# A change to a kernel

A Trainium2 kernel in raw Bass. Each change is traced through the code before it is run; then its result is given, and at the end why.

## The inputs

From the reference program:

~~~python
D_MODEL = 2048
BATCH = 1
SEQ = 256
DEPTH = 2
MIX_WIDTH = D_MODEL
RWKV_WIDTH = MIX_WIDTH // 2
RWKV_HEAD = 64
RWKV_HEADS = RWKV_WIDTH // RWKV_HEAD
DECAY_LORA = 64
ICLR_LORA = 64
VRES_LORA = 32
GATE_LORA = 128
ATTN_WIDTH = MIX_WIDTH - RWKV_WIDTH
ATTN_HEAD = 128
ATTN_HEADS = ATTN_WIDTH // ATTN_HEAD
MOBA_BLOCK = 256
MOBA_TOPK = 3
QUERY_CHUNK = 16
ROPE_THETA = 10000.0
D_FF = 4 * D_MODEL
NORM_EPS = 1e-6
LNX_EPS = 64e-5
N_SHIFT = 3 * RWKV_WIDTH + DECAY_LORA + ICLR_LORA + GATE_LORA
N_IN = N_SHIFT + 3 * ATTN_WIDTH
kernel_name = 'hybrid_rwkv7_moba_sandwich'
_drawn_inputs = setup_inputs
def setup_inputs(seed: int = 0) -> dict:
    key = jax.random.key(seed)
    ks = iter(jax.random.split(key, 32))
    nrm = lambda shape, scale: jax.random.normal(next(ks), shape, jnp.float32) * scale
    gain = lambda shape: 1.0 + nrm(shape, 0.05)
    unif = lambda shape: jax.random.uniform(next(ks), shape, jnp.float32)
    L, Lv, C = DEPTH, DEPTH - 1, RWKV_WIDTH
    return {
        'x': nrm((BATCH, SEQ, D_MODEL), 1.0),
        'norm_mix_pre': gain((L, D_MODEL)),
        'norm_mix_post': gain((L, D_MODEL)),
        'norm_mlp_pre': gain((L, D_MODEL)),
        'norm_mlp_post': gain((L, D_MODEL)),
        'w_in': nrm((L, D_MODEL, N_IN), D_MODEL ** -0.5),
        'w_in_vres': nrm((Lv, D_MODEL, VRES_LORA), D_MODEL ** -0.5),
        'shift_mu': unif((L, N_SHIFT)),
        'shift_mu_vres': unif((Lv, VRES_LORA)),
        'decay_w0': nrm((L, C), 0.5),
        'decay_w2': nrm((L, DECAY_LORA, C), 0.5 * DECAY_LORA ** -0.5),
        'iclr_a0': nrm((L, C), 0.5),
        'iclr_a2': nrm((L, ICLR_LORA, C), 0.5 * ICLR_LORA ** -0.5),
        'vres_v0': nrm((Lv, C), 0.5),
        'vres_v2': nrm((Lv, VRES_LORA, C), 0.5 * VRES_LORA ** -0.5),
        'gate_g2': nrm((L, GATE_LORA, C), GATE_LORA ** -0.5),
        'k_k': 0.85 + nrm((L, C), 0.05),
        'k_a': gain((L, C)),
        'r_k': nrm((L, RWKV_HEADS, RWKV_HEAD), 0.1),
        'lnx_gain': gain((L, C)),
        'lnx_bias': nrm((L, C), 0.01),
        'w_out': nrm((L, MIX_WIDTH, D_MODEL), MIX_WIDTH ** -0.5),
        'w_up': nrm((L, D_MODEL, D_FF), D_MODEL ** -0.5),
        'w_down': nrm((L, D_FF, D_MODEL), D_FF ** -0.5),
    }
def setup_inputs(seed=0):
    import zlib
    import numpy as np
    out = dict(_drawn_inputs(seed))
    spreads = {}
    factors = {'k_k': 4.206, 'lnx_bias': 5.364}
    for name, (base, spread) in spreads.items():
        noise = np.random.default_rng([zlib.crc32(name.encode()), seed]).standard_normal(out[name].shape)
        drawn = base * np.exp(spread * noise) if base else spread * noise
        out[name] = __import__('jax').numpy.asarray(drawn.astype(out[name].dtype))
    for name, factor in factors.items():
        out[name] = (out[name] * factor).astype(out[name].dtype)
    return out
~~~

## The kernel

This version passes the check below. Parts that the changes do not touch are left out, as marked.

~~~python
from contextlib import ExitStack
import numpy as np
import concourse.bass as bass
from concourse import mybir
F32 = mybir.dt.float32
F32R = mybir.dt.float32r
I8 = mybir.dt.uint8
ALU = mybir.AluOpType
ACT = mybir.ActivationFunctionType
AX = mybir.AxisListType
P = 128
SEQ = 256
D = 2048
DEPTH = 2
KT = D // P
C = 1024
HEAD = 64
PAIRS = C // P
N_SHIFT = 3 * C + 256
N_IN = N_SHIFT + 3 * C
FF = 4 * D
CHUNK = 64
NCH = SEQ // CHUNK
VRES = 32
DECAY_C = 0.5 * float(np.exp(-0.5))
SHIFT = DECAY_C * CHUNK
EPS = 1e-6
LNX_EPS = 64e-5
SCALE = P ** -0.5
LEVELS = 6
ROUND = 4
SK = 4
LEAD = 3
OUT_TILES = ((0, 1, 2, 3), (8, 9, 10, 11), (4, 5, 12, 13), (6, 7, 14, 15))
OUT_ORDER = ((0, 0), (0, 1), (0, 2), (1, 0), (1, 1), (1, 2), (0, 3), (1, 3))
MU, MU_V, W0, A0, V0, KK, KA, RK, LG, LB, NPRM = 0, 26, 27, 35, 43, 51, 59, 67, 75, 83, 91
HALF, HKA, OMKA, NKK, KK2, NDRV = 0, 24, 32, 40, 48, 56
C_ID, C_BLK, C_ONE, C_GRAM, C_CAUS, C_COS, C_SIN, C_SCAN, C_COL = 0, 128, 256, 384, 896, 1280, 1536, 1792, 2052
NCONST = C_COL + 4
def shape_constants():
    c = np.zeros((P, NCONST), np.float32)
    row, col = np.arange(P)[:, None], np.arange(P)[None, :]
# ... lines 43 to 66 left out
def trunk(nc, consts, levels, x, norm_mix_pre, norm_mix_post, norm_mlp_pre, norm_mlp_post, w_in, w_in_vres,
          shift_mu, shift_mu_vres, decay_w0, decay_w2, iclr_a0, iclr_a2, vres_v0, vres_v2,
          gate_g2, k_k, k_a, r_k, lnx_gain, lnx_bias, w_out, w_up, w_down, out):
    with ExitStack() as ctx:
        def sb(name, shape, dt=F32):
            return ctx.enter_context(nc.sbuf_tensor("b_" + name, shape, dt))
        def sem(name):
            return ctx.enter_context(nc.semaphore(name))
        bank = [ctx.enter_context(nc.psum_tensor(f"gemm_bank{i}", [P, 512], F32)) for i in range(4)]
        mb = [ctx.enter_context(nc.psum_tensor(f"mix_bank{i}", [P, 512], F32)) for i in range(4)]
# ... lines 77 to 85 left out
        prm = sb("prm", [P, 3, P])
        drv = sb("drv", [P, DEPTH, NDRV])
# ... lines 88 to 92 left out
        sh = sb("sh", [P, 3, SEQ])
        rn = sb("rn", [P, SEQ])
# ... lines 95 to 102 left out
        AR = sb("AR", [P, 2, 2, P])
# ... lines 104 to 106 left out
        AKV = sb("AKV", [P, 2, P])
        Rb = sb("Rb", [P, 2, P])
        U = sb("U", [P, 2, P])
# ... lines 110 to 112 left out
        yf = sb("yf", [P, SEQ])
        gs = sb("gs", [P, SEQ])
        small = sb("small", [P, 16])
        qr = sb("qr", [P, 2, SEQ])
        xs = sb("xs", [P, 2, SEQ])
        sm = sb("sm", [P, 384])
        vt = AKV
        Stmp = yf[:, 0:P]
        yof = yo[:, :, :].rearrange("p a b -> p (a b)")
        G = yof[:, 0:2048].rearrange("p (n g t) -> p n g t", n=4, g=4)
        TT = yof[:, 2048:3072].rearrange("p (n g t) -> p n g t", n=4, g=2)
        X = yof[:, 3072:3584].rearrange("p (n t) -> p n t", n=4)
        pt = yof[:, 3584:3968]
        ident = cst[:, C_ID:C_ID + P]
        blk = cst[:, C_BLK:C_BLK + P]
        ones = cst[:, C_ONE:C_ONE + P]
        col_shift, col_nshift = cst[:, C_COL:C_COL + 1], cst[:, C_COL + 1:C_COL + 2]
        col_eps, col_lnx = cst[:, C_COL + 2:C_COL + 3], cst[:, C_COL + 3:C_COL + 4]
# ... lines 131 to 148 left out
        sq_x, sum_x, root_x, inv_x, used_x = sem("sq_x"), sem("sum_x"), sem("root_x"), sem("inv_x"), sem("used_x")
        h_f, h_hi, h_ready = sem("h_f"), sem("h_hi"), sem("h_ready")
        out_turned, out_copied, stored = sem("out_turned"), sem("out_copied"), sem("stored")
        l_diff, l_shift, l_tanh, l_ready = sem("l_diff"), sem("l_shift"), sem("l_tanh"), sem("l_ready")
# ... lines 153 to 170 left out
        N_SLOTS = k
        def runs(l):
            return [(0, 4, False)] if l < DEPTH - 1 else [(0, 3, False), (3, 1, True)]
        def wait_alone(eng, semaphore, value):
            if not isinstance(value, int):
                value = eng.snap(eng.to_reg(value))
            eng.wait_ge(const_in, 48)
            eng.wait_ge(semaphore, value)
        def blocks(ap, lv, odd):
            dims = "p a" if len(ap.shape) == 3 else "p"
            ap = ap.rearrange(f"{dims} (n h b) -> {dims} n h b", h=2, b=1 << lv)
            return ap[:, :, :, odd, :] if dims == "p a" else ap[:, :, odd, :]
        def packed(ap, lv):
            dims = "p a" if len(ap.shape) == 3 else "p"
            return ap.rearrange(f"{dims} (n b) -> {dims} n b", b=1 << lv)
        def loop(eng, n, body):
            if n == 1:
                body(0)
            else:
                with eng.Fori(0, n) as i:
                    body(i)
# ... lines 192 to 194 left out
            def fetch(k, d, parts):
                r = k % ROUND
                if not (isinstance(d, int) and k + 4 * d < ROUND):
                    sp.wait_ge(hi_done, k + 4 * d - ROUND + 1)
                    sp.wait_ge(lo_done, k + 4 * d - ROUND + 1)
                for a, b, src in parts:
                    sp.dma_start(raw[r][:, :, a:b], src).then_inc(landed[r], 32 // len(parts))
            def view(w):
                return w.rearrange("(kt p) n -> p kt n", p=P)
            def pair_group(l, k, d, i, g):
                w = view(w_in[l])
                a, b = ((0, C), (2 * C, N_SHIFT), (N_SHIFT + C, N_SHIFT + 2 * C))[g]
                for j in range(4):
                    kts = slice(SK * j, SK * j + SK)
                    fetch(k + j, d, [(0, P, w[:, kts, bass.ds(a + i * P, P)]),
                                     (P, 2 * P, w[:, kts, bass.ds(b + i * P, P)])])
# ... lines 211 to 232 left out
                def turn(i):
                    pair_group(l, k + 8, i * 3, i, 2)
                    for g in range(2):
                        pair_group(l, k + 12 + 4 * g, i * 3, i + 1, g)
# ... lines 237 to 248 left out
                def turn(i):
                    for j in range(8):
                        fetch(k + 8 + j, i * 2, [(0, 256, w[:, SK * (j % 4):SK * (j % 4) + SK,
                                                            bass.ds(i * 512 + 512 + 256 * (j // 4), 256)])])
# ... lines 253 to 258 left out
                        def up_turn(i):
                            for j in range(8):
                                fetch(k + j, qq * 16 + i * 2,
                                      [(0, 256, up[:, SK * (j % 4):SK * (j % 4) + SK,
                                                   bass.ds(qq * D + i * 512 + 256 * (j // 4), 256)])])
                        loop(sp, 4, up_turn)
                        def down_turn(i):
                            for j in range(8):
                                fetch(k + 32 + j, qq * 16 + i * 2,
                                      [(0, 256, down[:, bass.ds(qq * KT + SK * (j % 4), SK),
                                                     bass.ds(i * 512 + 256 * (j // 4), 256)])])
# ... lines 270 to 299 left out
            def pair_weights(l, i):
                cols = bass.ds(i * P, P)
                pool.dma_start(lw[0:64, 0, :], decay_w2[l][:, cols]).then_inc(e["lw_in"], 16)
                pool.dma_start(lw[64:128, 0, :], iclr_a2[l][:, cols]).then_inc(e["lw_in"], 16)
                pool.dma_start(lw[:, 1, :], gate_g2[l][:, cols]).then_inc(e["lw_in"], 16)
                if l:
                    pool.dma_start(lw[0:VRES, 2, :], vres_v2[l - 1][:, cols]).then_inc(e["lw_in"], 16)
# ... lines 307 to 337 left out
        def _(pe):
# ... lines 339 to 354 left out
            def group(k, d, tiles, act, b0, made=None):
                if not (isinstance(tiles, int) and tiles <= 0):
                    pe.wait_ge(tile_out, tiles)
                for kt in range(KT):
                    if made is not None:
                        pe.wait_ge(h_ready, made + kt + 1)
                    tick(k + kt // SK, d, kt % SK, act, kt, b0, kt == 0, kt == KT - 1)
            def pair_ticks(a, b, k, d, tiles):
                for x in range(a, b):
                    g, kt = x // KT, x % KT
                    if kt == 0:
                        pe.wait_ge(tile_out, tiles + 2 * (g == 2))
                    tick(k + x // SK, d, x % SK, hT, kt, (2, 0, 2)[g], kt == 0, kt == KT - 1)
            def last_ticks(a, b, k, tiles):
                for x in range(a, b):
                    if x < KT:
                        pair_ticks(x, x + 1, k, 0, tiles)
                        continue
                    g, s = OUT_ORDER[(x - KT) // SK]
                    if x in (16, 28):
                        pe.wait_ge(tile_out, tiles + 2 * g)
                    tick(k + x // SK, 0, x % SK, mT, OUT_TILES[s][x % SK], 2 * g, x in (16, 28), x in (43, 47))
            def pre_norm(m, squares):
                for j in range(KT):
                    pe.wait_ge(squares, KT * m + j + 1)
                    mm(mb[0][:, 0:SEQ], ones, sh[:, j % 3, :], start=j == 0,
                       stop=j == KT - 1).then_inc(used_x if squares is sq_x else used_y, 1)
# ... lines 382 to 395 left out
                        j = 2 * b8 + q
                        m = turned(bk[:, 256 * q + P * u:256 * q + P * u + P], yx[:, u, P * j:P * j + P], ident)
                m.then_inc(x_turned, 1)
            def mixer(l, i, n, tiles, fill):
                V = n + 1
                pe.wait_ge(e["pair_done"], V)
                pe.wait_ge(e["kk_sq"], V)
                mm(mb[3][:, 0:SEQ], blk, rn[:, :], start=True, stop=True).then_inc(e["n2_sum"], 1)
                pe.wait_ge(e["lw_in"], 48 * n + 48 if l == 0 else 64 * n - 64)
                pe.wait_ge(l_shift, 2 + 3 * l)
                pe.wait_ge(l_tanh, 2 + 2 * l)
                pe.wait_ge(l_ready, 1 + l)
                mm(mb[0][:, 0:SEQ], lw[0:64, 0, :], lact[0:64, 0, :], start=True, stop=True).then_inc(e["lora_w"], 1)
                mm(mb[1][:, 0:SEQ], lw[64:P, 0, :], lact[64:P, 0, :], start=True, stop=True).then_inc(e["lora_a"], 1)
                mm(mb[2][:, 0:SEQ], lw[:, 1, :], lact[:, 1, :], start=True, stop=True).then_inc(e["lora_g"], 1)
                fill(3)
                pe.wait_ge(e["n2_root"], V)
                if l:
                    mm(mb[3][:, 0:SEQ], lw[0:VRES, 2, :], lact[0:VRES, 2, :], start=True,
                       stop=True).then_inc(e["lora_v"], 1)
                fill(5)
                pe.wait_ge(e["t1_ready"], V)
                if l:
                    pe.wait_ge(e["v_tanh"], V - PAIRS)
                mm(mb[3][:, SEQ:2 * SEQ], blk, t1[:, :], start=True, stop=True).then_inc(e["bonus_sum"], 1)
                fill(3)
                pe.wait_ge(e["w_tanh"], V)
                pe.wait_ge(e["a_tanh"], V)
                if l:
                    pe.wait_ge(e["v_ready"], V - PAIRS)
                pe.wait_ge(e["scaled"], 4 * n + 4)
                for u in range(2):
# ... lines 428 to 479 left out
                for c in range(NCH):
# ... lines 481 to 513 left out
                    if c == 0:
                        pe.wait_ge(e["roped"], V)
                        mm(mb[1][:, 0:P], qr[:, 0, 0:P], qr[:, 1, 0:P], start=True, stop=True)
                        mm(mb[1][:, P:3 * P], qr[:, 0, P:2 * P], qr[:, 1, :], start=True,
                           stop=True).then_inc(e["score_sum"], 1)
                    elif c < NCH - 1:
                        fill(1)
# ... lines 521 to 525 left out
                for j in range(3):
                    m = turned(mb[2][:, P * j:P * j + P], sm[:, P * j:P * j + P], ident)
                m.then_inc(e["p_turned"], 1)
                fill(2)
                pe.wait_ge(e["va_out"], V)
                pe.wait_ge(e["p_out"], V)
                mm(mb[1][:, 0:2 * P], vt[:, 0, :], pt[:, 0:2 * P], start=True, stop=False)
                mm(mb[1][:, P:2 * P], vt[:, 1, :], pt[:, 2 * P:3 * P], start=False, stop=True).then_inc(e["o_sum"], 1)
                fill(3)
                pe.wait_ge(e["y_norm"], V)
                for u in range(2):
                    m = turned(mb[0][:, P * u:P * u + P], yn[:, u, :], ident)
                m.then_inc(e["y_turned"], 1)
                fill(100)
            for l in range(DEPTH):
# ... lines 541 to 563 left out
                def filler(ticks, end):
                    at = [0]
                    def fill(m):
                        ticks(at[0], min(end, at[0] + m))
                        at[0] = min(end, at[0] + m)
                    return fill
                loop(pe, PAIRS - 1, lambda i: mixer(l, i, PAIRS * l + i, t + 4 + i * 6, filler(
                    lambda a, b: pair_ticks(a, b, k + 8, i * 3, t + 4 + i * 6), 48)))
                mixer(l, PAIRS - 1, PAIRS * l + PAIRS - 1, t + 46, filler(
                    lambda a, b: last_ticks(a, b, k + 92, t + 46), 40))
                pe.wait_ge(e["pair_done"], PAIRS * (l + 1) + 1)
                last_ticks(40, 48, k + 92, t + 46)
                k, t = start[l, "out"]
                def turn(i):
                    for g in range(2):
                        group(k + 8 + 4 * g, i * 2, t + 2 + 2 * g + i * 4, mT, 2 * g)
                loop(pe, 3, turn)
                def norms(m):
                    pre_norm(m, sq_y)
                    pe.wait_ge(root_y, m + 1)
# ... lines 584 to 589 left out
                        def up_turn(i):
                            for g in range(2):
                                group(k + 4 * g, qq * 16 + i * 2, t + 2 * g - 2 + qq * 32 + i * 4, hT, 2 * g,
                                      None if g else KT * (2 * l + 1))
                        loop(pe, 4, up_turn)
                        wait_alone(pe, tile_out, t + 16 + qq * 32)
                        def down_turn(i):
                            for g in range(2):
                                group(k + 32 + 4 * g, qq * 16 + i * 2, t + 16 + 2 * g - 2 + qq * 32 + i * 4, mT,
                                      2 * g)
# ... lines 600 to 612 left out
        def _(act):
            f = nc.scalar.activation
            def hi(k, d=0):
                if isinstance(d, int) and k + 4 * d >= N_SLOTS:
                    return
                r = k % ROUND
                act.wait_ge(landed[r], 32 * (k // ROUND + 1) + 32 * d)
                if not (isinstance(d, int) and k + 4 * d < ROUND):
                    act.wait_ge(slot_used, k + 4 * d - ROUND + 1)
                f(whi[r][:, :], raw[r][:, :, :].rearrange("p a b -> p (a b)"), ACT.Copy).then_inc(hi_done, 1)
            def halves(k, d, tiles, b0, n=2):
                act.wait_ge(slot_used, k + 4 * d + 1)
                if not (isinstance(tiles, int) and tiles <= 0):
                    act.wait_ge(tile_out, tiles)
                for b in range(n):
                    f(xl[:, b, :], bank[b0 + b][:, SEQ:2 * SEQ], ACT.Copy).then_inc(half_out, 1)
            def group(k, d, tiles, b0):
                for j in range(4):
                    hi(k + LEAD + j, d)
                halves(k + 3, d, tiles, b0)
            def squares(m, src, sem_in, n_in, sem_out, used):
                for j in range(KT):
                    act.wait_ge(sem_in, n_in + j + 1)
                    if KT * m + j >= 3:
                        act.wait_ge(used, KT * m + j - 2)
                    f(sh[:, j % 3, :], src[:, j, :], ACT.Square).then_inc(sem_out, 1)
            def x_norm(m):
                act.wait_ge(used_x, KT * (m + 1))
                f(t1[:, :], mb[0][:, 0:SEQ], ACT.Sqrt, bias=col_eps, scale=1.0 / D).then_inc(root_x, 1)
                for j in range(KT):
                    act.wait_ge(h_f, KT * m + j + 1)
                    f(hT[:, j, 0, :], yo[:, j, :], ACT.Copy).then_inc(h_hi, 1)
            def y_norm(m, tiles):
                act.wait_ge(tile_out, tiles)
                for j in range(KT):
                    if KT * m + j >= 3:
                        act.wait_ge(used_y, KT * m + j - 2)
                    if j < 3:
                        act.wait_ge(used_x, KT * (m + 1))
                    f(sh[:, j % 3, :], yo[:, j, :], ACT.Square).then_inc(sq_y, 1)
                act.wait_ge(used_y, KT * (m + 1))
                f(rn[:, :], mb[0][:, 0:SEQ], ACT.Sqrt, bias=col_eps, scale=1.0 / D).then_inc(root_y, 1)
            def mixer(l, i, n, tiles, step, finish):
                V = n + 1
                col = lambda c: prm[:, l, bass.ds(c + i, 1)]
                half = lambda c: drv[:, l, bass.ds(c + i, 1)]
                finish(-1)
                act.wait_ge(e["n2_sum"], V)
                f(rn[:, :], mb[3][:, 0:SEQ], ACT.Sqrt).then_inc(e["n2_root"], 1)
                act.wait_ge(e["lora_w"], V)
                f(eN[:, :, :].rearrange("p a b -> p (a b)"), mb[0][:, 0:SEQ], ACT.Tanh, bias=half(HALF),
                  scale=0.5).then_inc(e["w_tanh"], 1)
                act.wait_ge(e["lora_a"], V)
                f(ta[:, :], mb[1][:, 0:SEQ], ACT.Tanh, bias=half(HALF + 8), scale=0.5).then_inc(e["a_tanh"], 1)
                if l:
                    act.wait_ge(e["lora_v"], V - PAIRS)
                    f(kf[:, :], mb[3][:, 0:SEQ], ACT.Tanh, bias=half(HALF + 16), scale=0.5).then_inc(e["v_tanh"], 1)
                act.wait_ge(e["cum_ready"], V)
# ... lines 671 to 702 left out
                for c in range(NCH):
# ... lines 704 to 707 left out
                        step(7)
                    if c == 2:
                        finish(1)
                        step(8)
                    if c == 3:
                        act.wait_ge(e["nmax"], V)
                        for a, (x0, x1) in enumerate(((0, P), (P, 3 * P))):
                            f(sm[:, x0:x1], sm[:, x0:x1], ACT.Exp, bias=small[:, 10 + a:11 + a], scale=SCALE,
                              accum_out=small[:, 12 + a:13 + a]).then_inc(e["expd"], 1)
                act.wait_ge(e["va_turned"], V)
                f(vt[:, :, :].rearrange("p a b -> p (a b)"), mb[1][:, 0:256], ACT.Copy).then_inc(e["va_out"], 1)
                act.wait_ge(e["p_turned"], V)
                f(pt, mb[2][:, 0:384], ACT.Copy).then_inc(e["p_out"], 1)
                act.wait_ge(e["y_cen"], V)
                f(ysq[:, :, :], yn[:, :, :], ACT.Square).then_inc(e["y_sq"], 1)
                act.wait_ge(e["y_var"], V)
                f(small[:, 4:8], small[:, 4:8], ACT.Sqrt, bias=col_lnx, scale=1.0 / HEAD).then_inc(e["y_root"], 1)
                step(9)
                act.wait_ge(e["o_sum"], V)
                f(mT[:, bass.ds(PAIRS + i, 1), 0, :], mb[1][:, 0:256].unsqueeze(1), ACT.Copy).then_inc(e["o_hi"], 1)
                step(10)
                step(11)
                act.wait_ge(e["y_gated"], V)
                f(mT[:, bass.ds(i, 1), 0, :], yf[:, :].unsqueeze(1), ACT.Copy).then_inc(e["y_hi"], 1)
            act.wait_ge(const_in, 48)
            for j in range(LEAD):
# ... lines 734 to 739 left out
            for l in range(DEPTH):
# ... lines 741 to 755 left out
                def turn(i):
                    def finish(g):
                        halves(k + 11 + 4 * g, i * 3, t + 4 + 2 * g + i * 6, (2, 2, 0)[g + 1])
                    mixer(l, i, PAIRS * l + i, t + 4 + i * 6, lambda j: hi(k + 8 + j + LEAD, i * 3), finish)
                loop(act, PAIRS - 1, turn)
                def finish(g):
                    if g < 1:
                        halves(k + 95 + 4 * g, 0, t + 46 + 2 * g, 2)
                mixer(l, PAIRS - 1, PAIRS * l + PAIRS - 1, t + 46,
                      lambda j: hi(k + 92 + j + LEAD) if j < 10 else None, finish)
                k, t = start[l, "out"]
                for g in range(2):
                    hi(k + 6 + g + LEAD)
                    halves(k + 6 + g, 0, t + 2 * g, 2 * g)
                def turn(i):
                    for g in range(2):
                        group(k + 8 + 4 * g, i * 2, t + 4 + 2 * g + i * 4, 2 * g)
# ... lines 773 to 777 left out
                for q0, nq, last in runs(l):
                    def quarter(q):
                        qq = q + q0
                        def up_turn(i):
                            for g in range(2):
                                T = t + 2 * g + qq * 32 + i * 4
                                group(k + 4 * g, qq * 16 + i * 2, T, 2 * g)
                                for b in range(2):
                                    act.wait_ge(up_relu, 64 * l + 2 * g + b + 1 + qq * 16 + i * 4)
                                    f(mT[:, bass.ds(i * 4 + 2 * g + b, 1), 0, :],
                                      AR[:, b, :, :].rearrange("p a b -> p (a b)").unsqueeze(1),
                                      ACT.Copy).then_inc(up_hi, 1)
                        loop(act, 4, up_turn)
                        def down_turn(i):
                            for g in range(2):
                                group(k + 32 + 4 * g, qq * 16 + i * 2, t + 16 + 2 * g + qq * 32 + i * 4, 2 * g)
# ... lines 794 to 801 left out
        def _(dve):
            tt, ts, stt = nc.vector.tensor_tensor, nc.vector.tensor_scalar, nc.vector.scalar_tensor_tensor
            flat = lambda ap: ap.rearrange("p a b -> p (a b)")
            def lo(k, d=0):
                if isinstance(d, int) and k + 4 * d >= N_SLOTS:
                    return
                r = k % ROUND
                dve.wait_ge(hi_done, k + 4 * d + 1)
                tt(wlo[r][:, :], flat(raw[r][:, :, :]), whi[r][:, :].bitcast(F32), ALU.subtract).then_inc(lo_done, 1)
            def sums(tiles, b0, dest, n=2):
                for b in range(n):
                    dve.wait_ge(half_out, tiles + b + 1)
                    tt(dest(b), bank[b0 + b][:, 0:SEQ], xl[:, b, :], ALU.add).then_inc(tile_out, 1)
            def splits(k, d):
                for j in range(4):
                    lo(k + LEAD + j, d)
# ... lines 818 to 821 left out
                def rest(j):
                    dve.wait_ge(h_hi, KT * m + j + 1)
                    tt(hT[:, j, 1, :], yo[:, j, :], hT[:, j, 0, :].bitcast(F32), ALU.subtract).then_inc(h_ready, 1)
# ... lines 825 to 830 left out
            def y_norm(m, gain):
                dve.wait_ge(root_y, m + 1)
                nc.vector.reciprocal(rn[:, :], rn[:, :]).then_inc(inv_y, 1)
                dve.wait_ge(inv_y, m + 1)
                def add(j):
                    dve.wait_ge(scaled_y, KT * m + j + 1)
                    tt(xT[:, j, :], xT[:, j, :], yo[:, j, :], ALU.add).then_inc(step_y, 1)
                for j in range(KT):
                    stt(yo[:, j, :], yo[:, j, :], gain(j), rn[:, :], ALU.mult, ALU.mult).then_inc(scaled_y, 1)
                    if j:
                        add(j - 1)
                add(KT - 1)
                dve.wait_ge(step_y, KT * (m + 1))
            def gain(l, which):
                return lambda j: prm[:, 2, 64 * l + 16 * which + j:64 * l + 16 * which + j + 1]
            def mixer(l, i, n, tiles, step, finish):
                V = n + 1
                col = lambda c: prm[:, l, bass.ds(c + i, 1)]
                der = lambda c: drv[:, l, bass.ds(c + i, 1)]
                for m, j in enumerate((1, 0)):
                    dve.wait_ge(e["diffed"], 3 * n + m + 1)
                    stt(sh[:, j, :], dsh[:, j, :], col(MU + PAIRS * j), zt[:, j, 1:], ALU.mult,
                        ALU.add).then_inc(e["shifted"], 1)
                    if j:
                        dve.wait_ge(e["shifted"], 3 * n + 1)
                        stt(rn[:, :], sh[:, 1, :], der(KK2), sh[:, 1, :], ALU.mult, ALU.mult).then_inc(e["kk_sq"], 1)
                finish(-1)
                dve.wait_ge(e["w_tanh"], V)
                ts(ldc[:, :, 1:], eN[:, :, :], -DECAY_C, -DECAY_C, ALU.mult, ALU.add).then_inc(e["ld_ready"], 1)
                dve.wait_ge(e["ld_ready"], V)
                nc.vector.tensor_tensor_scan(flat(cs[:, :, :]), hp, flat(ldc[:, :, :]), 0.0, ALU.mult,
                                             ALU.add).then_inc(e["cum_ready"], 1)
                dve.wait_ge(tile_out, tiles)
                dve.wait_ge(e["diffed"], 3 * n + 3)
                stt(sh[:, 2, :], dsh[:, 2, :], col(MU + PAIRS * 2), zt[:, 2, 1:], ALU.mult,
                    ALU.add).then_inc(e["shifted"], 1)
                if l:
                    dve.wait_ge(e["v_tanh"], V - PAIRS)
                    ts(kf[:, :], kf[:, :], 0.5, 0.5, ALU.mult, ALU.add).then_inc(e["v_gate"], 1)
                    dve.wait_ge(e["shifted"], 3 * n + 3)
                    tt(yf[:, :].unsqueeze(1), vf[:, bass.ds(i, 1), :], sh[:, 2:3, :],
                       ALU.subtract).then_inc(e["v_diff"], 1)
                    dve.wait_ge(e["v_gate"], V - PAIRS)
                    dve.wait_ge(e["v_diff"], V - PAIRS)
                    tt(yf[:, :], yf[:, :], kf[:, :], ALU.mult).then_inc(e["v_gated"], 1)
                    dve.wait_ge(e["v_gated"], V - PAIRS)
                    tt(sh[:, 2, :], sh[:, 2, :], yf[:, :], ALU.add).then_inc(e["v_ready"], 1)
                dve.wait_ge(e["a_tanh"], V)
                ts(kf[:, :], ta[:, :], der(HKA), der(OMKA), ALU.mult, ALU.add).then_inc(e["kf_ready"], 1)
                ts(ta[:, :], ta[:, :], -0.5, -0.5, ALU.mult, ALU.add).then_inc(e["af_ready"], 1)
                dve.wait_ge(e["kf_ready"], V)
                tt(kf[:, :], sh[:, 1, :], kf[:, :], ALU.mult).then_inc(e["k2_ready"], 1)
                dve.wait_ge(e["k2_ready"], V)
                stt(t1[:, :], sh[:, 0, :], col(RK), kf[:, :], ALU.mult, ALU.mult).then_inc(e["t1_ready"], 1)
                step(0)
                dve.wait_ge(e["n2_root"], V)
                ts(rn[:, :], rn[:, :], 1e-12, None, ALU.max).then_inc(e["n2_max"], 1)
                dve.wait_ge(e["n2_max"], V)
                nc.vector.reciprocal(rn[:, :], rn[:, :]).then_inc(e["n2_inv"], 1)
                dve.wait_ge(e["n2_inv"], V)
                stt(rn[:, :], sh[:, 1, :], der(NKK), rn[:, :], ALU.mult, ALU.mult).then_inc(e["kk_ready"], 1)
                dve.wait_ge(e["kk_ready"], V)
                dve.wait_ge(e["af_ready"], V)
                tt(ta[:, :], rn[:, :], ta[:, :], ALU.mult).then_inc(e["b_ready"], 1)
                ch = lambda ap: ap.rearrange("p (u c t) -> p u c t", u=2, t=CHUNK)
                half = lambda j: AR[:, :, j, :].rearrange("p u (c t) -> p u c t", t=CHUNK)
                by_u = lambda ap: ap.rearrange("p (u c) t -> p u c t", u=2)
                dve.wait_ge(e["e_pos"], V)
                for u in range(2):
# ... lines 900 to 902 left out
                    tt(cc(AR[:, u, 0, :]), cc(rn[:, toks]), eP[:, c4, 0:CHUNK], ALU.mult)
                    tt(cc(AR[:, u, 1, :]), cc(sh[:, 0, toks]), eP[:, c4, 1:], ALU.mult).then_inc(e["scaled"], 1)
                dve.wait_ge(e["e_neg"], V)
                tt(flat(ktl[:, :, :]), kf[:, :], flat(eN[:, :, :]), ALU.mult).then_inc(e["scaled"], 1)
                dve.wait_ge(e["b_ready"], V)
                tt(flat(btl[:, :, :]), ta[:, :], flat(eN[:, :, :]), ALU.mult).then_inc(e["scaled"], 1)
                step(1)
                dve.wait_ge(e["bonus_sum"], V)
                if l:
                    dve.wait_ge(e["v_ready"], V - PAIRS)
                tt(t1[:, :], mb[3][:, SEQ:2 * SEQ], sh[:, 2, :], ALU.mult).then_inc(e["bonus_ready"], 1)
                step(2)
                for unit in range(4):
                    dve.wait_ge(e["gram_sum"], 4 * n + unit + 1)
                    tt(G[:, unit, :, :].rearrange("p a b -> p (a b)"), mb[(unit + 2) % 4][:, :],
                       cst[:, C_GRAM:C_GRAM + 512], ALU.mult).then_inc(e["gram_ready"], 1)
                step(3)
                wait_alone(dve, e["tt_reset"], 8 * n + 8)
                wait_alone(dve, e["n_turned"], V)
                wait_alone(dve, e["gram_ready"], 4 * n + 4)
# ... lines 923 to 926 left out
                    nc.vector.copy_predicated(blocks(TT[:, us, 0, :], 0, 0), mask(0, 0), blocks(n_t, 0, 0))
                    nc.vector.copy_predicated(blocks(TT[:, us, 1, :], 0, 1), mask(0, 1),
                                              blocks(G[:, us, 2, :], 0, 1)).then_inc(e["level_done"], 1)
                for lv in range(1, LEVELS):
                    for w in range(2):
                        us = slice(2 * w, 2 * w + 2)
                        wait_alone(dve, e["t_sum"], 2 * (LEVELS - 1) * n + 2 * lv - 1 + w)
# ... lines 934 to 941 left out
                    if lv == 2:
                        dve.wait_ge(tile_out, tiles + 2)
                        tt(qr[:, :, :], zt[:, 3:5, 1:],
                           cst[:, C_COS:C_COS + SEQ].unsqueeze(1).to_broadcast([P, 2, SEQ]),
# ... lines 946 to 965 left out
                for c in range(NCH):
# ... lines 967 to 970 left out
                    if c == 1:
# ... lines 972 to 975 left out
                        nc.vector.tensor_reduce(small[:, 8:9], sm[:, 0:P], AX.X, ALU.max)
                        nc.vector.tensor_reduce(small[:, 9:10], sm[:, P:3 * P], AX.X, ALU.max).then_inc(e["smax"], 1)
                    if c == 2:
                        dve.wait_ge(e["smax"], V)
                        ts(small[:, 10:12], small[:, 8:10], -SCALE, None, ALU.mult).then_inc(e["nmax"], 1)
                        finish(1)
                        step(8)
                    if c < NCH - 1:
                        dve.wait_ge(e["s_sum"], (NCH - 1) * n + c + 1)
                        stt(Stmp, mb[2][:, 0:P], eC[:, c:c + 1], blk, ALU.mult,
# ... lines 986 to 988 left out
                            ALU.add).then_inc(e["s_out"], 1)
                        if c < NCH - 2:
                            dve.wait_ge(e["s_out"], (NCH - 1) * n + c + 1)
                dve.wait_ge(e["expd"], 2 * n + 2)
                nc.vector.reciprocal(small[:, 14:16], small[:, 12:14]).then_inc(e["rsum"], 1)
                dve.wait_ge(e["rsum"], V)
                ts(sm[:, 0:P], sm[:, 0:P], small[:, 14:15], None, ALU.mult)
                ts(sm[:, P:3 * P], sm[:, P:3 * P], small[:, 15:16], None, ALU.mult).then_inc(e["probs"], 1)
                ys = mb[3][:, 0:256].rearrange("p (a b) -> p a b", b=HEAD)
                y4 = flat(yn[:, :, :]).rearrange("p (a b) -> p a b", b=HEAD)
                wide = lambda ap: ap.unsqueeze(2).to_broadcast([P, 4, HEAD])
                dve.wait_ge(e["y_sum"], 2 * n + 2)
                nc.vector.tensor_reduce(small[:, 0:4], ys, AX.X, ALU.add).then_inc(e["y_mean"], 1)
                dve.wait_ge(e["y_mean"], 2 * n + 1)
                ts(small[:, 0:4], small[:, 0:4], 1.0 / HEAD, None, ALU.mult).then_inc(e["y_mean"], 1)
                dve.wait_ge(e["y_mean"], 2 * n + 2)
                tt(y4, ys, wide(small[:, 0:4]), ALU.subtract).then_inc(e["y_cen"], 1)
# ... lines 1006 to 1008 left out
                dve.wait_ge(e["y_root"], V)
                nc.vector.reciprocal(small[:, 4:8], small[:, 4:8]).then_inc(e["y_rinv"], 1)
                dve.wait_ge(e["y_rinv"], V)
                tt(y4, y4, wide(small[:, 4:8]), ALU.mult).then_inc(e["y_norm"], 1)
                step(9)
                dve.wait_ge(e["o_hi"], V)
                tt(mT[:, bass.ds(PAIRS + i, 1), 1, :], mb[1][:, 0:256].unsqueeze(1),
                   mT[:, bass.ds(PAIRS + i, 1), 0, :].bitcast(F32), ALU.subtract)
# ... lines 1017 to 1051 left out
            for l in range(DEPTH):
# ... lines 1053 to 1069 left out
                dve.wait_ge(l_tanh, 2 * l + 2)
                ts(lact[:, 1, :], lact[:, 1, :], 0.5, 0.5, ALU.mult, ALU.add).then_inc(l_ready, 1)
                k, t = start[l, "pairs"]
                def place(g):
                    return lambda b: zt[:, 2 * g + b, 1:]
# ... lines 1075 to 1077 left out
                def turn(i):
                    def finish(g):
                        sums(t + 4 + 2 * g + i * 6, (2, 2, 0)[g + 1], place((1, 2, 0)[g + 1]))
                    mixer(l, i, PAIRS * l + i, t + 4 + i * 6, lambda j: lo(k + 8 + j + LEAD, i * 3), finish)
                loop(dve, PAIRS - 1, turn)
                def finish(g):
                    if g < 1:
                        sums(t + 46 + 2 * g, 2, place(g + 2))
                mixer(l, PAIRS - 1, PAIRS * l + PAIRS - 1, t + 46,
                      lambda j: lo(k + 92 + j + LEAD) if j < 10 else None, finish)
                k, t = start[l, "out"]
                hidden = lambda a: lambda b: yo[:, bass.ds(a + b, 1), :].rearrange("p a b -> p (a b)")
                for g in range(2):
                    lo(k + 6 + g + LEAD)
                    sums(t + 2 * g, 2 * g, lambda b: yo[:, 2 * g + b, :])
                def turn(i):
                    for g in range(2):
                        splits(k + 8 + 4 * g, i * 2)
                        sums(t + 4 + 2 * g + i * 4, 2 * g, hidden(i * 4 + 4 + 2 * g))
# ... lines 1097 to 1100 left out
                for q0, nq, last in runs(l):
                    def quarter(q):
                        qq = q + q0
                        def up_turn(i):
                            for g in range(2):
                                splits(k + 4 * g, qq * 16 + i * 2)
                                T = t + 2 * g + qq * 32 + i * 4
                                M = 64 * l + 2 * g + qq * 16 + i * 4
# ... lines 1109 to 1121 left out
                        def down_turn(i):
                            for g in range(2):
                                splits(k + 32 + 4 * g, qq * 16 + i * 2)
                                T = t + 16 + 2 * g + qq * 32 + i * 4
                                M = 64 * l + 2 * g + qq * 16 + i * 4
# ... lines 1127 to 1146 left out
_INS = ["x", "norm_mix_pre", "norm_mix_post", "norm_mlp_pre", "norm_mlp_post", "w_in", "w_in_vres", "shift_mu",
        "shift_mu_vres", "decay_w0", "decay_w2", "iclr_a0", "iclr_a2", "vres_v0", "vres_v2", "gate_g2", "k_k", "k_a",
        "r_k", "lnx_gain", "lnx_bias", "w_out", "w_up", "w_down"]
def kernel(**inputs):
# ... lines 1151 to 1157 left out
    args = [nc.dram_tensor(name, a.shape, mybir.dt.from_np(a.dtype), kind="ExternalInput").ap()
            for name, a in arrays.items()]
    out = nc.dram_tensor("out_0", (1, SEQ, D), F32, kind="ExternalOutput").ap()
# ... lines 1161 to 1164 left out
~~~

## The check

Each version is built for the chip and then run in the instruction-level simulator with its race detector on. The run must end, and the outputs must be finite and agree with the reference within bounds. A version can fail by a data race, a semaphore race, a deadlock, NaN or inf, wrong values, a read of memory that it has not written, or a refusal by the build. The simulator fills memory that was never written with NaN and refuses most reads of bytes that still belong to an earlier tile. The race detector takes semaphore waits and drains, with what follows from them, as order. Queue order serves between TensorE's matmuls and transposes, except in the row-tile case below; on another engine it does not order a compute instruction's write after an earlier compute instruction's read, whatever the distance. It also counts as data races, when nothing orders them, two engines on one PSUM bank and 32-partition quadrant, reads included; two matmuls from different row tiles of one tiling mode into one bank and quadrant; and two Pool instructions in which different Q7 cores both read or both write the same 16 partitions, the cores being counted from each operand's start partition. A wait on an engine's compute instruction covers its earlier compute instructions. Most reads of SBUF or PSUM bytes last written under another tensor's name are refused, padding included.

## Change 1, to the kernel above

~~~diff
--- before.py
+++ after.py
@@ -113,6 +113,7 @@
         yf = sb("yf", [P, SEQ])
         gs = sb("gs", [P, SEQ])
         small = sb("small", [P, 16])
+        spare = sb("spare", [P, 1])
         qr = sb("qr", [P, 2, SEQ])
         xs = sb("xs", [P, 2, SEQ])
         sm = sb("sm", [P, 384])
@@ -396,11 +397,12 @@
                         j = 2 * b8 + q
                         m = turned(bk[:, 256 * q + P * u:256 * q + P * u + P], yx[:, u, P * j:P * j + P], ident)
                 m.then_inc(x_turned, 1)
-            def mixer(l, i, n, tiles, fill):
+            def key_norms(n):
+                pe.wait_ge(e["kk_sq"], n + 1)
+                mm(mb[0][:, SEQ:2 * SEQ], blk, rn[:, :], start=True, stop=True).then_inc(e["n2_sum"], 1)
+            def mixer(l, i, n, tiles, fill, more=True):
                 V = n + 1
                 pe.wait_ge(e["pair_done"], V)
-                pe.wait_ge(e["kk_sq"], V)
-                mm(mb[3][:, 0:SEQ], blk, rn[:, :], start=True, stop=True).then_inc(e["n2_sum"], 1)
                 pe.wait_ge(e["lw_in"], 48 * n + 48 if l == 0 else 64 * n - 64)
                 pe.wait_ge(l_shift, 2 + 3 * l)
                 pe.wait_ge(l_tanh, 2 + 2 * l)
@@ -408,12 +410,10 @@
                 mm(mb[0][:, 0:SEQ], lw[0:64, 0, :], lact[0:64, 0, :], start=True, stop=True).then_inc(e["lora_w"], 1)
                 mm(mb[1][:, 0:SEQ], lw[64:P, 0, :], lact[64:P, 0, :], start=True, stop=True).then_inc(e["lora_a"], 1)
                 mm(mb[2][:, 0:SEQ], lw[:, 1, :], lact[:, 1, :], start=True, stop=True).then_inc(e["lora_g"], 1)
-                fill(3)
-                pe.wait_ge(e["n2_root"], V)
                 if l:
                     mm(mb[3][:, 0:SEQ], lw[0:VRES, 2, :], lact[0:VRES, 2, :], start=True,
                        stop=True).then_inc(e["lora_v"], 1)
-                fill(5)
+                fill(7)
                 pe.wait_ge(e["t1_ready"], V)
                 if l:
                     pe.wait_ge(e["v_tanh"], V - PAIRS)
@@ -526,6 +526,8 @@
                 for j in range(3):
                     m = turned(mb[2][:, P * j:P * j + P], sm[:, P * j:P * j + P], ident)
                 m.then_inc(e["p_turned"], 1)
+                if more:
+                    key_norms(n + 1)
                 fill(2)
                 pe.wait_ge(e["va_out"], V)
                 pe.wait_ge(e["p_out"], V)
@@ -567,10 +569,14 @@
                         ticks(at[0], min(end, at[0] + m))
                         at[0] = min(end, at[0] + m)
                     return fill
+                if l:
+                    pe.wait_ge(e["pair_done"], PAIRS + 1)
+                pe.wait_ge(inv_x, 2 * l + 1)
+                key_norms(PAIRS * l)
                 loop(pe, PAIRS - 1, lambda i: mixer(l, i, PAIRS * l + i, t + 4 + i * 6, filler(
                     lambda a, b: pair_ticks(a, b, k + 8, i * 3, t + 4 + i * 6), 48)))
                 mixer(l, PAIRS - 1, PAIRS * l + PAIRS - 1, t + 46, filler(
-                    lambda a, b: last_ticks(a, b, k + 92, t + 46), 40))
+                    lambda a, b: last_ticks(a, b, k + 92, t + 46), 40), False)
                 pe.wait_ge(e["pair_done"], PAIRS * (l + 1) + 1)
                 last_ticks(40, 48, k + 92, t + 46)
                 k, t = start[l, "out"]
@@ -652,13 +658,13 @@
                     f(sh[:, j % 3, :], yo[:, j, :], ACT.Square).then_inc(sq_y, 1)
                 act.wait_ge(used_y, KT * (m + 1))
                 f(rn[:, :], mb[0][:, 0:SEQ], ACT.Sqrt, bias=col_eps, scale=1.0 / D).then_inc(root_y, 1)
-            def mixer(l, i, n, tiles, step, finish):
+            def key_norms(n):
+                act.wait_ge(e["n2_sum"], n + 1)
+                f(rn[:, :], mb[0][:, SEQ:2 * SEQ], ACT.Sqrt).then_inc(e["n2_root"], 1)
+            def mixer(l, i, n, tiles, step, finish, more=True):
                 V = n + 1
-                col = lambda c: prm[:, l, bass.ds(c + i, 1)]
                 half = lambda c: drv[:, l, bass.ds(c + i, 1)]
                 finish(-1)
-                act.wait_ge(e["n2_sum"], V)
-                f(rn[:, :], mb[3][:, 0:SEQ], ACT.Sqrt).then_inc(e["n2_root"], 1)
                 act.wait_ge(e["lora_w"], V)
                 f(eN[:, :, :].rearrange("p a b -> p (a b)"), mb[0][:, 0:SEQ], ACT.Tanh, bias=half(HALF),
                   scale=0.5).then_inc(e["w_tanh"], 1)
@@ -708,12 +714,12 @@
                         step(7)
                     if c == 2:
                         finish(1)
-                        step(8)
                     if c == 3:
                         act.wait_ge(e["nmax"], V)
                         for a, (x0, x1) in enumerate(((0, P), (P, 3 * P))):
                             f(sm[:, x0:x1], sm[:, x0:x1], ACT.Exp, bias=small[:, 10 + a:11 + a], scale=SCALE,
                               accum_out=small[:, 12 + a:13 + a]).then_inc(e["expd"], 1)
+                        f(spare[:, :], col_eps, ACT.Sqrt)
                 act.wait_ge(e["va_turned"], V)
                 f(vt[:, :, :].rearrange("p a b -> p (a b)"), mb[1][:, 0:256], ACT.Copy).then_inc(e["va_out"], 1)
                 act.wait_ge(e["p_turned"], V)
@@ -722,6 +728,9 @@
                 f(ysq[:, :, :], yn[:, :, :], ACT.Square).then_inc(e["y_sq"], 1)
                 act.wait_ge(e["y_var"], V)
                 f(small[:, 4:8], small[:, 4:8], ACT.Sqrt, bias=col_lnx, scale=1.0 / HEAD).then_inc(e["y_root"], 1)
+                if more:
+                    key_norms(n + 1)
+                step(8)
                 step(9)
                 act.wait_ge(e["o_sum"], V)
                 f(mT[:, bass.ds(PAIRS + i, 1), 0, :], mb[1][:, 0:256].unsqueeze(1), ACT.Copy).then_inc(e["o_hi"], 1)
@@ -757,12 +766,13 @@
                     def finish(g):
                         halves(k + 11 + 4 * g, i * 3, t + 4 + 2 * g + i * 6, (2, 2, 0)[g + 1])
                     mixer(l, i, PAIRS * l + i, t + 4 + i * 6, lambda j: hi(k + 8 + j + LEAD, i * 3), finish)
+                key_norms(PAIRS * l)
                 loop(act, PAIRS - 1, turn)
                 def finish(g):
                     if g < 1:
                         halves(k + 95 + 4 * g, 0, t + 46 + 2 * g, 2)
                 mixer(l, PAIRS - 1, PAIRS * l + PAIRS - 1, t + 46,
-                      lambda j: hi(k + 92 + j + LEAD) if j < 10 else None, finish)
+                      lambda j: hi(k + 92 + j + LEAD) if j < 10 else None, finish, False)
                 k, t = start[l, "out"]
                 for g in range(2):
                     hi(k + 6 + g + LEAD)
@@ -843,17 +853,23 @@
                 dve.wait_ge(step_y, KT * (m + 1))
             def gain(l, which):
                 return lambda j: prm[:, 2, 64 * l + 16 * which + j:64 * l + 16 * which + j + 1]
-            def mixer(l, i, n, tiles, step, finish):
-                V = n + 1
+            def key_norms(l, i, n):
                 col = lambda c: prm[:, l, bass.ds(c + i, 1)]
-                der = lambda c: drv[:, l, bass.ds(c + i, 1)]
                 for m, j in enumerate((1, 0)):
                     dve.wait_ge(e["diffed"], 3 * n + m + 1)
                     stt(sh[:, j, :], dsh[:, j, :], col(MU + PAIRS * j), zt[:, j, 1:], ALU.mult,
                         ALU.add).then_inc(e["shifted"], 1)
-                    if j:
-                        dve.wait_ge(e["shifted"], 3 * n + 1)
-                        stt(rn[:, :], sh[:, 1, :], der(KK2), sh[:, 1, :], ALU.mult, ALU.mult).then_inc(e["kk_sq"], 1)
+                dve.wait_ge(e["shifted"], 3 * n + 1)
+                stt(rn[:, :], sh[:, 1, :], drv[:, l, bass.ds(KK2 + i, 1)], sh[:, 1, :], ALU.mult,
+                    ALU.mult).then_inc(e["kk_sq"], 1)
+            def mixer(l, i, n, tiles, step, finish, more=True):
+                V = n + 1
+                col = lambda c: prm[:, l, bass.ds(c + i, 1)]
+                der = lambda c: drv[:, l, bass.ds(c + i, 1)]
+                dve.wait_ge(e["n2_root"], V)
+                ts(rn[:, :], rn[:, :], 1e-12, None, ALU.max).then_inc(e["n2_max"], 1)
+                dve.wait_ge(e["n2_max"], V)
+                nc.vector.reciprocal(rn[:, :], rn[:, :]).then_inc(e["n2_inv"], 1)
                 finish(-1)
                 dve.wait_ge(e["w_tanh"], V)
                 ts(ldc[:, :, 1:], eN[:, :, :], -DECAY_C, -DECAY_C, ALU.mult, ALU.add).then_inc(e["ld_ready"], 1)
@@ -882,11 +898,6 @@
                 tt(kf[:, :], sh[:, 1, :], kf[:, :], ALU.mult).then_inc(e["k2_ready"], 1)
                 dve.wait_ge(e["k2_ready"], V)
                 stt(t1[:, :], sh[:, 0, :], col(RK), kf[:, :], ALU.mult, ALU.mult).then_inc(e["t1_ready"], 1)
-                step(0)
-                dve.wait_ge(e["n2_root"], V)
-                ts(rn[:, :], rn[:, :], 1e-12, None, ALU.max).then_inc(e["n2_max"], 1)
-                dve.wait_ge(e["n2_max"], V)
-                nc.vector.reciprocal(rn[:, :], rn[:, :]).then_inc(e["n2_inv"], 1)
                 dve.wait_ge(e["n2_inv"], V)
                 stt(rn[:, :], sh[:, 1, :], der(NKK), rn[:, :], ALU.mult, ALU.mult).then_inc(e["kk_ready"], 1)
                 dve.wait_ge(e["kk_ready"], V)
@@ -906,6 +917,7 @@
                 tt(flat(ktl[:, :, :]), kf[:, :], flat(eN[:, :, :]), ALU.mult).then_inc(e["scaled"], 1)
                 dve.wait_ge(e["b_ready"], V)
                 tt(flat(btl[:, :, :]), ta[:, :], flat(eN[:, :, :]), ALU.mult).then_inc(e["scaled"], 1)
+                step(0)
                 step(1)
                 dve.wait_ge(e["bonus_sum"], V)
                 if l:
@@ -916,7 +928,6 @@
                     dve.wait_ge(e["gram_sum"], 4 * n + unit + 1)
                     tt(G[:, unit, :, :].rearrange("p a b -> p (a b)"), mb[(unit + 2) % 4][:, :],
                        cst[:, C_GRAM:C_GRAM + 512], ALU.mult).then_inc(e["gram_ready"], 1)
-                step(3)
                 wait_alone(dve, e["tt_reset"], 8 * n + 8)
                 wait_alone(dve, e["n_turned"], V)
                 wait_alone(dve, e["gram_ready"], 4 * n + 4)
@@ -927,6 +938,7 @@
                     nc.vector.copy_predicated(blocks(TT[:, us, 0, :], 0, 0), mask(0, 0), blocks(n_t, 0, 0))
                     nc.vector.copy_predicated(blocks(TT[:, us, 1, :], 0, 1), mask(0, 1),
                                               blocks(G[:, us, 2, :], 0, 1)).then_inc(e["level_done"], 1)
+                step(3)
                 for lv in range(1, LEVELS):
                     for w in range(2):
                         us = slice(2 * w, 2 * w + 2)
@@ -979,7 +991,6 @@
                         dve.wait_ge(e["smax"], V)
                         ts(small[:, 10:12], small[:, 8:10], -SCALE, None, ALU.mult).then_inc(e["nmax"], 1)
                         finish(1)
-                        step(8)
                     if c < NCH - 1:
                         dve.wait_ge(e["s_sum"], (NCH - 1) * n + c + 1)
                         stt(Stmp, mb[2][:, 0:P], eC[:, c:c + 1], blk, ALU.mult,
@@ -989,6 +1000,8 @@
                             ALU.add).then_inc(e["s_out"], 1)
                         if c < NCH - 2:
                             dve.wait_ge(e["s_out"], (NCH - 1) * n + c + 1)
+                if more:
+                    key_norms(l, i + 1, n + 1)
                 dve.wait_ge(e["expd"], 2 * n + 2)
                 nc.vector.reciprocal(small[:, 14:16], small[:, 12:14]).then_inc(e["rsum"], 1)
                 dve.wait_ge(e["rsum"], V)
@@ -1010,6 +1023,7 @@
                 nc.vector.reciprocal(small[:, 4:8], small[:, 4:8]).then_inc(e["y_rinv"], 1)
                 dve.wait_ge(e["y_rinv"], V)
                 tt(y4, y4, wide(small[:, 4:8]), ALU.mult).then_inc(e["y_norm"], 1)
+                step(8)
                 step(9)
                 dve.wait_ge(e["o_hi"], V)
                 tt(mT[:, bass.ds(PAIRS + i, 1), 1, :], mb[1][:, 0:256].unsqueeze(1),
@@ -1079,12 +1093,13 @@
                     def finish(g):
                         sums(t + 4 + 2 * g + i * 6, (2, 2, 0)[g + 1], place((1, 2, 0)[g + 1]))
                     mixer(l, i, PAIRS * l + i, t + 4 + i * 6, lambda j: lo(k + 8 + j + LEAD, i * 3), finish)
+                key_norms(l, 0, PAIRS * l)
                 loop(dve, PAIRS - 1, turn)
                 def finish(g):
                     if g < 1:
                         sums(t + 46 + 2 * g, 2, place(g + 2))
                 mixer(l, PAIRS - 1, PAIRS * l + PAIRS - 1, t + 46,
-                      lambda j: lo(k + 92 + j + LEAD) if j < 10 else None, finish)
+                      lambda j: lo(k + 92 + j + LEAD) if j < 10 else None, finish, False)
                 k, t = start[l, "out"]
                 hidden = lambda a: lambda b: yo[:, bass.ds(a + b, 1), :].rearrange("p a b -> p (a b)")
                 for g in range(2):
~~~

### Trace

1. The diff in order.
 - `sb("spare", [P, 1])`: 4 bytes per partition, written by an ACT Sqrt.
 - PE: the norm matmul leaves `mixer` for `key_norms(n)`. Its output moves from `mb[3][:, 0:SEQ]` to `mb[0][:, SEQ:2*SEQ]`.
 - PE `mixer`: the waits on `kk_sq` and `n2_root` go, `fill(3)` and `fill(5)` become `fill(7)`, and `lora_v` still writes `mb[3][:, 0:SEQ]`.
 - PE: `key_norms(n + 1)` after `p_turned`; a first call before the pair loop, after `inv_x` and, for l = 1, `pair_done`.
 - ACT: the Sqrt into `rn` now reads `mb[0][:, SEQ:2*SEQ]`, after `y_root` for the next pair and once before the loop. `step(8)` moves behind it, and a Sqrt into `spare` follows the Exps.
 - DVE: `shifted` and `kk_sq` move to `key_norms`, after the chunk loop; the max and reciprocal on `rn` open the mixer; steps 0, 3 and 8 move later.

2. `spare`: ACT writes it from `col_eps`, a constant covered by `act.wait_ge(const_in, 48)`. No printed line reads it. SBUF to SBUF with P partitions and one element is legal. Growth is trivial.

3. Does DVE overwrite `sh[:, 0:2]` too early for pair n+1? The readers of pair n are DVE operations: `kk_sq`, `kf`, `t1`, `kk_ready`, and the `AR[:, u, 1, :]` multiply that increments `scaled`. PE waits for `scaled` at 4n+4 and later posts `gram_sum`; DVE waits for `gram_sum` before the chunk loop. Those reads are therefore finished before the overwrite. `rn` is read last by `b_ready` and the AR multiplies, which the same chain covers, and `dve.wait_ge(e["b_ready"], V)` adds to it.

4. Is the input of the next pair there? `finish(1)` at c == 2 sums banks 0 and 1 into `place(0)`, which is `zt[:, 0:2, 1:]`. Its slot is k+15 in `halves(k + 11 + 4 * g)`, so it needs ticks 0 to 31 only. DVE then waits for `diffed` at 3(n+1)+1. The Pool code that increments `diffed` is left out, so whether it does so this early stays open.

5. Can the moved steps starve PE? `step(j)` serves slot k+11+j, four ticks a slot. Step 0 gives ticks 12 to 15; printed PE fills before the wait on `scaled` are 7 + 3 = 10 ticks, numbers 0 to 9, so none needs it. Step 3 gives ticks 24 to 27 and step 8 ticks 44 to 47. How many ticks PE issues before `n_turned` and `p_turned` lies in the left-out part of `mixer`; nothing printed puts them past the limit. In the last mixer `fill` ends at 40, slot k+101, while step 8 serves k+103, so that trip is safe.

6. The bank of the moved norm. Before, ACT's Sqrt read bank `mb[3]`, and the next PE write there, `lora_v`, stood behind `pe.wait_ge(e["n2_root"], V)`. The loras for w, a and g used banks 0, 1 and 2, so they could run during that Sqrt. Now the Sqrt reads `mb[0]`. The Trainium skill's PSUM page says that two engines on one bank and quadrant collide whatever the columns, so the split into columns 0:256 and 256:512 does not separate them. The question is which wait lies between that Sqrt and the next PE write to `mb[0]`.

7. First trip, l = 0, n = 0. PE waits `inv_x >= 1`, then `kk_sq >= 1`, writes `mb[0][:, 256:512]` and posts `n2_sum = 1`. The mixer then waits for `pair_done >= 1`, `lw_in >= 48`, `l_shift >= 2`, `l_tanh >= 2`, `l_ready >= 1`, and issues `mm(mb[0][:, 0:SEQ], lw[0:64, 0, :], ...)` for `lora_w`. ACT meanwhile waits `n2_sum >= 1` and reads `mb[0][:, 256:512]` over all 128 partitions.

8. Does any of those five waits imply `n2_root = 1`?
 - `pair_done >= 1`: the earlier code waited for this same value before issuing the norm matmul of n = 0, and it ran to its end. So that increment could not depend on `n2_root`.
 - `l_tanh >= 2`: DVE waits for it before incrementing `l_ready`, which precedes its `key_norms(l, 0, PAIRS * l)`. It is thus met before `kk_sq`, before the Sqrt.
 - `l_ready >= 1`: same place, before `kk_sq`.
 - `lw_in >= 48`: Pool's weight DMAs, 3 × 16. The printed `pair_weights` holds no wait on ACT; its caller is left out.
 - `l_shift >= 2`: the producer is not printed; it makes the shared lora activations whose tanh is already counted above, a layer-level job with no printed tie to a pair's norm.
 PE has no `n2_root` wait left among the printed lines: both the wait and its protection were deleted.

9. So on PE the `lora_w` matmul follows the norm matmul with nothing after it that ACT must have finished, and ACT starts reading at the very moment PE is free to write. Full `mb[0]` is shared, all four quadrants. Queue order on PE says nothing about ACT.

10. Is the second layer closed? For l = 1 the added wait is `pair_done >= 9`, and the mixer asks V = 9 again, already met. `lora_w` of n = 8 again follows `key_norms(8)` unguarded.

11. Steady trips. For n = 1 to 7 the `lora_w` write waits for `pair_done`, counted at the end of the former pair. ACT's Sqrt precedes `y_hi` there; the increment of `pair_done` is unprinted. Another write to `mb[0]` comes sooner: `turned(mb[0][:, P*u:...], yn...)` after `y_norm`. That follows `y_root`, which ACT posts before its Sqrt for n+1, so `y_norm` does not cover the Sqrt. Only a tick 44, through hi and lo of slot k+19, would do so, and whether `fill(2)` or `fill(3)` reaches it depends on left-out fills. A second place under suspicion, possibly closed.

12. Numbers: `blk` times squares into 256 fp32 columns stays inside one bank, and `start=True` in the bank clears only written bits of data already consumed or overwritten by later `start=True` groups. Values alone would be right.

13. Weighing. The open questions in steps 4 and 5 concern unseen lines with no printed evidence of a stall. The collision of steps 7 to 9 is in the first mixer of the first layer, and the printed waits leave ACT's read of `mb[0]` and PE's `lora_w` write to it unordered on every schedule. The forecast is a data race, of the PSUM bank kind.

Verdict before the run: it fails with a data race (chance of passing: 7 in 100).

### Result

The version failed with a data race.

~~~text
PsumBankConflict: PSUM bank conflict (core 0): Activation READ(mix_bank0) and the earlier PE WRITE(mix_bank0) both use PSUM bank 4, partitions 0-31, and nothing orders them: the earlier instruction is PE instruction #245 and engine Activation is only synchronized with PE instructions through #244.
Prior Instruction I-1874 :  PE Matmult wait:S[l_ready]>=1 out=[dt.float32@mix_bank0_set:[[512, 128], [1, 256]]] in=[dt.float32@b_lact_set:[[768, 64], [1, 256]], dt.float32@b_lw_set:[[384, 64], [1, 128]]] start_tensor_calc=True stop_tensor_calc=True tile_size=(64, 128) tile_position=(0, 0)  update:S[m_lora_w]++1
Current Instruction I-5928 : ACT Activation wait:S[m_n2_sum]>=1 out=[dt.float32@b_rn_set:[[256, 128], [1, 256]]] in=[dt.float32@mix_bank0_set+256:[[512, 128], [1, 256]], 0, 1, 0] func=ActivationFunctionType.Sqrt  update:S[m_n2_root]++1
~~~

## Trying a fix

Steps 7 to 9 found it: PE #245 is the `lora_w` matmul waiting on `l_ready`, I-5928 the Sqrt on `mix_bank0+256`, unordered in bank 4. A repair must make PE wait for `n2_root`, there and before the `yn` turn that step 11 suspects.

~~~diff
--- before.py
+++ after.py
@@ -408,4 +408,5 @@
                 pe.wait_ge(l_tanh, 2 + 2 * l)
                 pe.wait_ge(l_ready, 1 + l)
+                pe.wait_ge(e["n2_root"], V)
                 mm(mb[0][:, 0:SEQ], lw[0:64, 0, :], lact[0:64, 0, :], start=True, stop=True).then_inc(e["lora_w"], 1)
                 mm(mb[1][:, 0:SEQ], lw[64:P, 0, :], lact[64:P, 0, :], start=True, stop=True).then_inc(e["lora_a"], 1)
@@ -536,4 +537,6 @@
                 fill(3)
                 pe.wait_ge(e["y_norm"], V)
+                if more:
+                    pe.wait_ge(e["n2_root"], V + 1)
                 for u in range(2):
                     m = turned(mb[0][:, P * u:P * u + P], yn[:, u, :], ident)
~~~

Both writes to `mb[0]` now follow the Sqrt that reads it. PE posts the matching `n2_sum` before either wait, and ACT needs only that and `y_root`, so the printed code has no cycle; the last pair skips the V + 1 wait. The remaining risk is what the first fault may have hidden: `diffed` coming too late from unprinted Pool code, moved slot steps starving unseen fills, or an unprinted reader of `mb[0]`. A pass is more likely than not. Chance of passing: 77 in 100.

The patched version passed the check.

The pass confirms that the two waits together leave no race or stall in the simulator; this version was not run on a chip. The patch cures the fault and keeps the change's moves. It gives up running the loras during a layer's first Sqrt. In later trips of a layer the V + 1 wait already orders `lora_w`. No run tested either wait alone, so the need for the second is not proven.

## Why change 1 failed

The rule is on the Trainium skill's PSUM page: a TensorE write and a ScalarE read may not overlap in one bank and quadrant, even at disjoint columns. In the passing kernel the Sqrt read `mb[3]`, and `n2_root` stood before PE's next write there.

A chip would be harmed where the two overlap: the page measures such pairs as colliding, with wrong data read. This kernel on a chip: not run.

The trace in hindsight. The forecast before the run was right, and steps 7 to 9 decided it.

One slip, in step 6: "the next PE write there, `lora_v`" holds only for l = 1. In layer 0, where the run failed, it is the `bonus_sum` matmul into `mb[3][:, SEQ:2*SEQ]`. The `n2_root` wait stood before both, so the conclusion holds.

Step 11's second place, the `turned` writes to `mb[0]` after `y_norm`, received its own wait in the patched version; whether it would race alone is not run. Steps 4, 5 and 11 rested partly on left-out lines. The patched version keeps the moves of steps 4 and 5, so the simulator met no stall there.

To carry over. When a change moves a matmul's output to another PSUM bank, list the accesses to the new bank, in any columns of the same quadrants, that come before and after the matmul and its reader. For any two of them on different engines, find a wait or a chain of waits that orders them.
